# A change to a kernel

A Trainium2 kernel in raw Bass. Each change is traced through the code before it is run; then its result is given, and at the end why.

## The inputs

From the reference program:

~~~python
D_MODEL = 1024
BATCH = 1
SEQ = 512
DEPTH = 2
GRID_W = 64
CTX_LEN = 256
D_SSM = 512
D_FNET = 512
SSM_GROUP = 16
N_SSM_GROUPS = D_SSM // SSM_GROUP
STATE = 64
N_FNET_HEADS = 4
FNET_HEAD = D_FNET // N_FNET_HEADS
D_FF = 2816
N_MOD = 9
EPS = 1e-6
DT_MIN = 1e-3
DT_MAX = 1e-1
POS_BASE = 10000.0
kernel_name = "hybrid_s5_fnet_macaron_adaln_block"
_drawn_inputs = setup_inputs
def setup_inputs(seed: int = 0) -> dict:
    key = jax.random.key(seed)
    ks = jax.random.split(key, 24)
    f32 = jnp.float32
    D = D_MODEL
    G, P, H = N_SSM_GROUPS, STATE, SSM_GROUP
    nrm = lambda k, shape, s: jax.random.normal(k, shape, f32) * s
    n_idx = jnp.arange(P, dtype=f32)
    return {
        "x": nrm(ks[0], (BATCH, SEQ, D), 1.0),
        "c": nrm(ks[1], (BATCH, D), 1.0),
        "ctx": nrm(ks[2], (BATCH, CTX_LEN, D), 1.0),
        "c_ctx": nrm(ks[3], (D,), 1.0),
        "w_ada": nrm(ks[4], (DEPTH, D, N_MOD * D), 0.5 * D ** -0.5),
        "b_ada": nrm(ks[5], (DEPTH, N_MOD * D), 0.01),
        "norm_g": 1.0 + nrm(ks[6], (DEPTH, 6, D), 0.02),
        "ffn1_gu": nrm(ks[7], (DEPTH, D, 2 * D_FF), D ** -0.5),
        "ffn1_down": nrm(ks[8], (DEPTH, D_FF, D), D_FF ** -0.5),
        "ffn2_gu": nrm(ks[9], (DEPTH, D, 2 * D_FF), D ** -0.5),
        "ffn2_down": nrm(ks[10], (DEPTH, D_FF, D), D_FF ** -0.5),
        "w_in": nrm(ks[11], (DEPTH, D, D_SSM + D_FNET), D ** -0.5),
        "w_out": nrm(ks[12], (DEPTH, D_SSM + D_FNET, D), (D_SSM + D_FNET) ** -0.5),
        "ssm_lam_re": -0.5 + nrm(ks[13], (DEPTH, 2, G, P), 0.01),
        "ssm_lam_im": math.pi * n_idx + nrm(ks[14], (DEPTH, 2, G, P), 0.01),
        "ssm_log_dt": jax.random.uniform(ks[15], (DEPTH, 2, G), f32, math.log(DT_MIN), math.log(DT_MAX)),
        "ssm_b_re": nrm(ks[16], (DEPTH, 2, G, P, H), (2 * H) ** -0.5),
        "ssm_b_im": nrm(ks[17], (DEPTH, 2, G, P, H), (2 * H) ** -0.5),
        "ssm_c_re": nrm(ks[18], (DEPTH, 2, G, H, P), 2 ** -0.5),
        "ssm_c_im": nrm(ks[19], (DEPTH, 2, G, H, P), 2 ** -0.5),
        "ssm_d": nrm(ks[20], (DEPTH, D_SSM), 1.0),
        "w_glu": nrm(ks[21], (DEPTH, D_SSM, D_SSM), D_SSM ** -0.5),
        "w_fmix": nrm(ks[22], (DEPTH, N_FNET_HEADS, FNET_HEAD, FNET_HEAD), FNET_HEAD ** -0.5),
    }
def setup_inputs(seed=0):
    import zlib
    import numpy as np
    out = dict(_drawn_inputs(seed))
    spreads = {}
    factors = {'b_ada': 3.746, 'norm_g': 4.388, 'ssm_lam_re': 8.0}
    for name, (base, spread) in spreads.items():
        noise = np.random.default_rng([zlib.crc32(name.encode()), seed]).standard_normal(out[name].shape)
        drawn = base * np.exp(spread * noise) if base else spread * noise
        out[name] = __import__('jax').numpy.asarray(drawn.astype(out[name].dtype))
    for name, factor in factors.items():
        out[name] = (out[name] * factor).astype(out[name].dtype)
    return out
~~~

## The kernel

This version passes the check below. Parts that the changes do not touch are left out, as marked.

~~~python
import math
from contextlib import ExitStack
import numpy as np
import concourse.bass as bass
from concourse import mybir
DEPTH, D, SEQ, CTX = 2, 1024, 512, 256
TOK = SEQ + CTX
FF = 2816
KC = D // 128
FC = FF // 128
NMOD = 9
EPS = 1e-6
# ... lines 13 to 19 left out
CCH = CTX // T8
# ... lines 21 to 29 left out
RIDE = 3
# ... lines 31 to 38 left out
def token_segments(tok0):
    return [(CTX, TOK, LAT)] if tok0 else [(0, CTX, CTXV), (CTX, TOK, LAT)]
def build(nc, x, c, ctx_in, c_ctx, w_ada, b_ada, norm_g, ffn1_gu, ffn1_down, ffn2_gu, ffn2_down, w_in, w_out,
# ... lines 42 to 69 left out
    siluC = keep("siluC", [128, KC, 2])
# ... lines 71 to 95 left out
    adaP = sb("adaP", [128, RIDE * 128], 206)
# ... lines 97 to 132 left out
    za, zb, zc, zd, zp = (sb(n, [128, QT, NCH], 150 + 3 * i) for i, n in enumerate(("za", "zb", "zc", "zd", "zp")))
# ... lines 134 to 138 left out
    ctxCS = sb("ctxCS", [128, 2, 2, CTX], 32)
    seqS = sb("seqS", [128, 4, SEQ], 48)
    PQ = sb("PQ", [128, 2, 6, 2, 128], 122)
    Ws = [sb(f"Ws{q}", [128, 2, QT, 128], kb) for q, kb in enumerate((72, 88, 100, 138))]
    Tz = [sb(f"Tz{q}", [128, QG, 128], kb) for q, kb in enumerate((80, 96, 108, 134))]
# ... lines 144 to 148 left out
    ps = stack.enter_context(nc.psum_tensor("ps", [128, 8, 512], f32))
# ... lines 150 to 155 left out
    x_d = scratch("x_d", [128, KC * TOK])
    raw_ready = [sem(f"raw_ready{i}") for i in range(RAW_SLOTS)]
    w_hi = sem("w_hi")
    w_lo = sem("w_lo")
    w_used = sem("w_used")
    dve_chain, pool_chain = sem("dve_chain"), sem("pool_chain")
    counts = {"dve": 0, "pool": 0}
    def dlink(dve, ins):
        counts["dve"] += 1
        ins.then_inc(dve_chain, 1)
    def dsync(dve):
        dve.wait_ge(dve_chain, counts["dve"])
    def plink(pool, ins):
        counts["pool"] += 1
        ins.then_inc(pool_chain, 1)
        pool.wait_ge(pool_chain, counts["pool"])
    ada_first = [sem(f"ada_first{i}") for i in range(6)]
    ada_ready = [sem("ada_ready0"), sem("ada_ready1")]
    ada_step = sem("ada_step")
    ada_used = sem("ada_used")
    ada_rows = sem("ada_rows")
# ... lines 177 to 182 stand in the diff
    GEN_COUNTS = {"rows": 16 * 4, "ct_ps": 1, "ct": 1, "v_made": PIECES,
                  "w_made": PIECES, "vt_ps": PIECES, "vt": PIECES, "tz_ps": PIECES, "strip_taken": PIECES,
                  "vt_store": 16 * PIECES, "w_store": 16 * PIECES, "e_store": 16 * PIECES, "strip_store": 16 * QP * HC,
                  "fmix_in": 32, "cw_ps": 1, "cw": 1}
    MIX_COUNTS = {"proj_read": 8, "dft": 48, "u_store0": 32, "u_store1": 32, "b_ps": HC, "b_read": HC, "turned": HC,
                  "scanned": HC, "states": HC, "states_im": HC, "pq_ps": HC, "pq": HC, "f_ps": HC, "f_hi": HC, "f_lo": HC,
                  "y_ps": HC, "y_taken": HC, "y_store0": 32, "y_store1": 32, "y_back": 16 * QG, "g_hi": HC, "g_lo": HC,
                  "of_read": 8, "of_ps": 4, "glu_ps": 2, "os_ps": 4, "sig": HC, "gated": HC, "cat_hi": HC, "cat_lo": HC, "o_read": 8,
                  "set_u": 16 * T8, "set_v": 32, "set_e": 32, "set_c": 16 * (1 + T8)}
    down_ready = sem("down_ready")
    gate_read = sem("gate_read")
    up_read = sem("up_read")
    down_read = sem("down_read")
    mid_hi = sem("mid_hi")
    mid_lo = sem("mid_lo")
    sq_y = sem("sq_y")
    sum_y, all_y = sem("sum_y"), sem("all_y")
    ss_y = sem("ss_y")
    sd_y = sem("sd_y")
    rs_y = sem("rs_y")
    bc_y = sem("bc_y")
# ... lines 204 to 212 left out
    h_lo = sem("h_lo")
# ... lines 214 to 246 left out
    y_store = [sem("y_store0"), sem("y_store1")]
    y_back = [sem(f"y_back{q}") for q in range(HC)]
    turned = sem("turned")
    of_read = sem("of_read")
    of_ps = sem("of_ps")
    os_ps = sem("os_ps")
    g_hi = sem("g_hi")
    g_lo = sem("g_lo")
    glu_ps = sem("glu_ps")
    sig = sem("sig")
    gated = sem("gated")
    cat_hi = sem("cat_hi")
    cat_lo = sem("cat_lo")
    o_read = sem("o_read")
    set_u = [sem(f"set_u{q}") for q in range(HC)]
    set_v = [sem("set_v0"), sem("set_v1")]
    set_e = [sem("set_e0"), sem("set_e1")]
    set_c = [sem(f"set_c{q}") for q in range(HC)]
    made = {"ffn": 0, "mix": 0, "post": 0, "pre": 0, "gen": 0, "spill": 0}
    class Section:
        def __init__(self, kind, totals):
# ... lines 268 to 280 stand in the diff
        F.spill = make_spill() if gen else None
        F.slots = 3 if gen else 4
        F.gu = gu[layer].rearrange("(k p) n -> p k n", p=128)
        F.down = down[layer].rearrange("(f p) n -> p f n", p=128)
        return F
    def make_norm(layer, k, tok0, weight, S=None):
        N = Section("post", {})
        N.spill = S.spill if S else None
        N.layer, N.k, N.tok0, N.weight = layer, k, tok0, weight
        return N
    def make_pre(layer, k, tok0):
        N = Section("pre", {})
        N.layer, N.k, N.tok0, N.sq = layer, k, tok0, sq
        N.banks = (4, 5) if k == 1 else (6, 7)
        return N
    def make_mixer(tag, layer, gen):
        nonlocal unit
        M = Section("mix", MIX_COUNTS)
        M.tag, M.layer, M.base = tag, layer, unit
        unit += 8 + 2 + 8
        M.late = [unit + 2]
        M.gen = gen
        M.spill = make_spill()
        M.tok0 = CTX if layer == DEPTH - 1 else 0
        M.c0 = M.tok0 // T8
# ... lines 306 to 317 stand in the diff
    plan.append(("ffn", F2_0, make_norm(0, 2, 0, 0.5), make_pre(1, 0, 0)))
    plan.append(("ffn", F1_1, make_norm(1, 0, 0, 0.5, F1_1), make_pre(1, 1, 0)))
    plan.append(("mix", M1, make_norm(1, 1, CTX, 1.0, M1), make_pre(1, 2, CTX)))
    plan.append(("ffn", F2_1, make_norm(1, 2, CTX, 0.5), None))
    pres = [pre_first] + [p[3] for p in plan[:-1]]
    for p, pre, N in zip(plan, pres, [None] + [p[2] for p in plan]):
        p[1].pre = pre
        pre.after = N
    NU = unit
    s_par, s_dt, s_xin, s_pos, s_id = sem("s_par"), sem("s_dt"), sem("s_xin"), sem("s_pos"), sem("s_id")
    s_exp, s_lam, s_parps, s_parT, s_silu, s_lamps = (sem("s_exp"), sem("s_lam"), sem("s_parps"), sem("s_parT"),
                                                      sem("s_silu"), sem("s_lamps"))
    s_xps, s_xctx, s_red, s_trig = sem("s_xps"), sem("s_xctx"), sem("s_red"), sem("s_trig")
    s_ops, s_ocp, s_out, s_xlat = sem("s_ops"), sem("s_ocp"), sem("s_out"), sem("s_xlat")
    def seg_ps(bank_ctx, bank_lat, vec):
        return ps[:, bank_lat, 0:SEQ] if vec == LAT else ps[:, bank_ctx, 0:CTX]
    def halves(tok0):
        return [(CTX, SEQ)] if tok0 else [(0, TOK // 2), (TOK // 2, TOK // 2)]
    def ps_pair(slot, tok0):
        return ps[:, 2 * slot, 0:SEQ] if tok0 else ps[:, 2 * slot:2 * slot + 2, 0:TOK // 2]
    def sb_pair(t, tok0):
        return t[:, CTX:TOK] if tok0 else t[:, 0:TOK].rearrange("p (h w) -> p h w", h=2)
# ... lines 340 to 346 left out
    def split_hi(act, n):
# ... lines 348 to 350 left out
        if n >= SPLIT_SLOTS:
            act.wait_ge(w_used, n - SPLIT_SLOTS + 1)
# ... lines 353 to 359 left out
    def three(pairs, dst, first, last):
        n = 0
        for wh, wl, xh, xl in pairs:
            for a, b in ((wh, xh), (wh, xl), (wl, xh)):
                ins = nc.tensor.matmul(dst, a, b, start=first and n == 0, stop=last and n == 3 * len(pairs) - 1)
                n += 1
        return ins
    def project(tok0, slot, wpairs, xh, xl, shift=0):
        for i, (t0, w) in enumerate(halves(tok0)):
            t0 -= shift
            ins = three([(a, b, xh[:, k, t0:t0 + w], xl[:, k, t0:t0 + w]) for k, (a, b) in enumerate(wpairs)],
# ... lines 371 to 375 left out
    def first_groups(pe, base, count, pre):
        pe.wait_ge(w_lo, base + count)
        for k in range(KC):
            pe.wait_ge(h_lo, KC * pre.nth + k + 1)
            for u in range(count):
                wh, wl = wtile(base + u)
                for i, (t0, w) in enumerate(halves(pre.tok0)):
                    ins = three([(wh[:, k, :], wl[:, k, :], hH[:, k, t0:t0 + w], hL[:, k, t0:t0 + w])],
                                ps[:, 2 * u + i, 0:w], k == 0, k == KC - 1)
                if k == KC - 1:
                    ins.then_inc(w_used, 1)
    def ffn_sync(sp, F):
        def gate_up(f, i):
            load_unit(sp, F.base + i, F.gu[:, :, f * 128:(f + 1) * 128])
            load_unit(sp, F.base + i + 1, F.gu[:, :, FF + f * 128:FF + (f + 1) * 128])
        gate_up(0, 0)
        gate_up(1, 2)
        for s in range(NPH - 1):
            gate_up(2 * s + 2, 4 + 6 * s)
            gate_up(2 * s + 3, 6 + 6 * s)
            if s == 0 and F.gen:
                gen_sync(sp, F.layer, F)
            for j in range(2):
                load_unit(sp, F.base + 8 + 6 * s + j, F.down[:, 2 * s + j, :])
        for j in range(2):
            load_unit(sp, F.base + 6 * NPH - 2 + j, F.down[:, FC - 2 + j, :])
        if F.gen:
            sp.wait_ge(e_store, F.gen.n0["e_store"] + 16 * PIECES)
            sp.dma_start(fmixW[:], w_fmix[F.layer].rearrange("n p d -> p n d")).then_inc(fmix_in, 16)
# ... lines 405 to 435 stand in the diff
            for j in range(RIDE):
                ins = nc.tensor.matmul(ps[32 * j:32 * j + 2, bank, col:col + 128], siluC[:, k, :],
                                       ada_early[R][:, k, j * 128:(j + 1) * 128], start=k == 0, stop=k == KC - 1)
        ins.then_inc(ada_used, 1)
    def ada_turn(pe, R, bank, col):
        pe.wait_ge(ada_rows, R + 1)
        nc.tensor.transpose(ps[:, bank, col:col + 128], modrow[:], ident[:]).then_inc(ada_turned, 1)
    def take_rows(act, R, bank, col):
        act.wait_ge(ada_used, R + 1)
        if R >= 1:
            act.wait_ge(ada_turned, R)
        else:
            act.wait_ge(s_id, 5)
        for j in range(RIDE):
            ins = nc.scalar.activation(modrow[32 * j:32 * j + 2, :], ps[32 * j:32 * j + 2, bank, col:col + 128], ACT.Copy)
        ins.then_inc(ada_rows, 1)
    def take_turned(act, R, bank, col):
        act.wait_ge(ada_turned, R + 1)
        nc.scalar.activation(modraw[:, R * RIDE:(R + 1) * RIDE, :],
                             ps[:, bank, col:col + 32 * RIDE].rearrange("p (a b) -> p a b", b=32)[:, :, 0:2], ACT.Copy)\
            .then_inc(ada_taken, 1)
    def ada_columns(pe, R, bank, col):
        pe.wait_ge(ada_step, STEPS * (R - FIRST_RIDES + 1))
# ... lines 459 to 462 left out
        ins.then_inc(ada_used, 1)
    def take_columns(act, R, bank, col):
        act.wait_ge(ada_used, R + 1)
        nc.scalar.activation(modraw[:, R * RIDE:(R + 1) * RIDE, :],
                             ps[:, bank, col:col + 2 * RIDE].rearrange("p (a b) -> p a b", b=2), ACT.Copy)\
            .then_inc(ada_taken, 1)
    def tile_slot(F, g):
        return g % F.slots
    def wait_tile(pe, F, g):
        if g < 4:
            pair, part = 0, g
        elif (g - 4) % 12 < 4 and g < 4 + 12 * (NPH - 1):
            pair, part = (g - 4) // 12 + 1, (g - 4) % 12
        else:
            done = 12 * (NPH - 1) if g >= 4 + 12 * (NPH - 1) else 12 * ((g - 4) // 12) + 4
            p, m = min((g - 4) // 12, NPH - 1), g - 4 - done
            pe.wait_ge(down_read, F.n0["down_read"] + KC * (p + 1) + m + 1)
            return
        if part % 2 == 0:
            pe.wait_ge(gate_read, F.n0["gate_read"] + 2 * pair + part // 2 + 1)
# ... lines 483 to 491 stand in the diff
            pe.wait_ge(w_lo, n + 1)
            wh, wl = wtile(n)
            project(F.tok0, tile_slot(F, g), [(wh[:, k, :], wl[:, k, :]) for k in range(KC)], hH, hL).then_inc(w_used, 1)
        def down(i, g, p, between=None):
            n = F.base + i
            pe.wait_ge(w_lo, n + 2)
            pe.wait_ge(mid_lo, F.n0["mid_lo"] + 2 * p + 2)
# ... lines 499 to 505 stand in the diff
                                ps[:, 2 * tile_slot(F, g + m) + h, 0:w], True, True)
                if m < KC - 1:
                    ins.then_inc(down_ready, 1)
                if m == 3 and between:
                    between()
            ins.then_inc(w_used, 2)
        first_groups(pe, F.base, 3, pre)
# ... lines 513 to 520 stand in the diff
                gen_columns(pe, F.gen)
            if piece is not None:
                gen_lags(pe, F.gen, piece)
        down(6 * NPH - 2, 4 + 12 * (NPH - 1), NPH - 1)
        if F.gen:
            head_weights(pe, F.gen)
    def head_weights(pe, S):
        pe.wait_ge(fmix_in, S.n0["fmix_in"] + 32)
        pe.wait_ge(strip_taken, S.n0["strip_taken"] + PIECES)
        for n in range(HC):
            for a in range(2):
                col = (n % 2) * 256 + a * 128
                ins = nc.tensor.matmul(ps[:, 6 + n // 2, col:col + 128], headDft[:, a, :], fmixW[:, n, :], start=True,
                                       stop=True)
# ... lines 535 to 568 stand in the diff
            split_hi(act, F.base + 8 + 6 * s + 3)
            split_hi(act, F.base + 9 + 6 * s + 3)
            if F.gen and s == 0:
                gen_take_columns(act, F.gen)
            if piece is not None:
                gen_take_lags(act, F.gen, piece)
        for m in range(KC):
            square_y(act, N, F, m)
    def ffn_vector(dve, F):
        for m in range(KC):
            nc.vector.memset(yT[:, m, F.tok0:TOK], 0.0).then_inc(down_read, 1)
        def up(i, g, f):
            dve.wait_ge(w_used, F.base + i + 1)
            dve.wait_ge(gate_read, F.n0["gate_read"] + f + 1)
            if f >= 2:
                dve.wait_ge(mid_hi, F.n0["mid_hi"] + f - 1)
                dve.wait_ge(mid_lo, F.n0["mid_lo"] + f - 1)
            nc.vector.tensor_tensor(sb_pair(midF[:, f % 2, :], F.tok0), ps_pair(tile_slot(F, g), F.tok0),
                                    sb_pair(sgate[:, f % 2, :], F.tok0), ALU.mult).then_inc(up_read, 1)
            split_lo(dve, F.base + i + 3)
# ... lines 589 to 598 stand in the diff
                    dve.wait_ge(w_used, F.base + i + 2)
# ... lines 600 to 624 stand in the diff
        return quarter_scratch(t, layer, q, n)[:, :, d * QP:(d + 1) * QP, :]
    def gen_sync(sp, l, F):
        sp.wait_ge(x_spill, 16 * F.spill)
        sp.wait_ge(h_lo, KC * F.pre.nth + KC)
        for i, (bt, ct) in enumerate(((b_re, c_re), (b_im, c_im))):
            sp.dma_start(brow[:, i], bt[l].rearrange("d (q g) p h -> (g p) (d q) h", g=2)).then_inc(rows, 16)
            sp.dma_start(crow[:, i], ct[l].rearrange("d (q g) h p -> (g h) (d q) p", g=8)).then_inc(rows, 16)
    def gen_columns(pe, S):
        pe.wait_ge(rows, S.n0["rows"] + 16 * 4)
        idv = ident[:].rearrange("r (a g h) -> r g a h", a=QP, g=2)
        for i in range(2):
            for b in range(2 * HC):
                for g2 in range(2):
                    ins = nc.tensor.matmul(ps[g2 * NST:(g2 + 1) * NST, 6 + i, b * NST:(b + 1) * NST], crow[:, i, b, :],
                                           idv[:, g2], start=True, stop=True)
        ins.then_inc(ct_ps, 1)
    def gen_take_columns(act, S):
        act.wait_ge(ct_ps, S.n0["ct_ps"] + 1)
        nc.scalar.activation(CTr[:].rearrange("p t h -> p (t h)"), ps[:, 6, :], ACT.Copy)
        nc.scalar.activation(CTi[:].rearrange("p t h -> p (t h)"), ps[:, 7, :], ACT.Copy, scale=-1.0).then_inc(ct, 1)
    def gen_turn(pe, S, i):
# ... lines 646 to 659 left out
    def gen_lags(pe, S, i):
# ... lines 661 to 663 left out
        def lag_term(c0, c1, a, dd, rhs, first, last):
            for p in range(QP):
                for g2 in range(2):
                    half = slice(g2 * NST, (g2 + 1) * NST)
                    ins = nc.tensor.matmul(ps[32 * p:32 * p + 32, 6 + g2, c0:c1], Bw[half, a, dd, p, :], rhs(half, a, dd, p),
                                           start=first, stop=last)
# ... lines 670 to 694 left out
    def spill_x(pool, S, pre):
        if pre.after:
            wait_x(pool, pre.after, POOL_CHUNKS[-1])
            wait_x(pool, pre.after, DVE_CHUNKS[-1])
# ... lines 699 to 703 left out
        pool.wait_ge(h_lo, KC * pre.nth + KC)
    def reload_x(pool):
        pool.dma_start(xT[:].rearrange("p k t -> p (k t)"), x_d).then_inc(x_back, 16)
    def gen_pool(pool, F):
        l, S = F.layer, F.gen
        tt = nc.gpsimd.tensor_tensor
        spill_x(pool, F, F.pre)
# ... lines 711 to 719 left out
        for a, b, o, op in ((0, 1, BbR, ALU.subtract), (1, 0, BbI, ALU.add)):
# ... lines 721 to 741 left out
        def state_in(i):
# ... lines 743 to 747 left out
            spread(gV, (BbR, BbI), k0, k1, d * NPAIR + q * QP, (ALU.subtract, ALU.add), v_made)
        def state_out(i):
# ... lines 750 to 762 left out
            spread(gW, (CTr, CTi), k0, k1, d * NPAIR + q * QP, (ALU.add, ALU.subtract), w_made)
            pool.wait_ge(w_made, S.n0["w_made"] + i + 1)
            pool.dma_start(piece_of(W_d, l, i, 128), gW[:]).then_inc(w_store, 16)
        def skip_lag(q):
# ... lines 767 to 770 left out
            at = strip[:, :, 112:128]
            plink(pool, tt(at, at, dterm[:], ALU.add))
# ... lines 773 to 775 left out
        def phases(i):
# ... lines 777 to 782 left out
            for j in range(NPIV):
# ... lines 784 to 793 left out
                plink(pool, tt(EG[:, 1, :, n:n + w], a, b, ALU.add))
            pool.dma_start(piece_of(E_d, l, i, NCH), EG[:]).then_inc(e_store, 16)
        def pivots():
            for j in range(NPIV - 1):
# ... lines 798 to 802 left out
                plink(pool, tt(pt[:, 3], pt[:, 0], pt[:, 0], ALU.add))
                plink(pool, tt(pt[:, 0], pt[:, 2], pt[:, 2], ALU.mult))
                plink(pool, tt(pt[:, 1], pt[:, 3], pt[:, 3], ALU.mult))
                plink(pool, tt(pt[:, 0], pt[:, 0], pt[:, 1], ALU.add))
                plink(pool, nc.gpsimd.tensor_scalar(pt[:, 0], pt[:, 0], -0.5, 1.5, ALU.mult, ALU.add))
# ... lines 808 to 822 left out
    def y_ready(eng, S, m):
        if S.tag.startswith("f"):
            eng.wait_ge(down_read, S.n0["down_read"] + KC * NPH + m + 1)
        else:
            eng.wait_ge(o_read, S.n0["o_read"] + m + 1)
    def add_squares(pool, N):
        for m in range(1, KC - 1):
            pool.wait_ge(sq_y, KC * N.nth + m + 1)
            ins = nc.gpsimd.tensor_tensor(sumY[:, N.tok0:TOK], (sq[:, 0] if m == 1 else sumY)[:, N.tok0:TOK],
                                          sq[:, m, N.tok0:TOK], ALU.add)
# ... lines 833 to 835 left out
    def add_last_squares(dve, N):
        dve.wait_ge(sum_y, N.nth + 1)
        dve.wait_ge(sq_y, KC * N.nth + KC)
        nc.vector.tensor_tensor(sumY[:, N.tok0:TOK], sumY[:, N.tok0:TOK], sq[:, KC - 1, N.tok0:TOK], ALU.add)\
# ... lines 840 to 842 left out
    def wait_x(eng, N, m):
        if m in POOL_CHUNKS:
            eng.wait_ge(x_new_pool, len(POOL_CHUNKS) * N.nth + POOL_CHUNKS.index(m) + 1)
        else:
            eng.wait_ge(x_new, len(DVE_CHUNKS) * N.nth + DVE_CHUNKS.index(m) + 1)
    def add_to_x(eng, engine, N, m, done):
        engine.tensor_tensor(xT[:, m, N.tok0:TOK], xT[:, m, N.tok0:TOK], tmpN[:, m % 2, N.tok0:TOK], ALU.add)\
# ... lines 850 to 853 left out
    def post_pool(pool, N):
        wait_back(pool, N)
        for m in POOL_CHUNKS:
            pool.wait_ge(y_norm, KC * N.nth + m + 1)
# ... lines 858 to 863 left out
    def spread_matmuls(pe, bank_ctx, bank_lat, tok0):
        for b in range(tok0 // 128, TOK // 128):
            bank, col = (bank_ctx, b * 128) if b < 2 else (bank_lat, b * 128 - CTX)
# ... lines 867 to 869 left out
    def post_tensor(pe, N, S):
        pe.wait_ge(all_y, N.nth + 1)
        stat_matmuls(pe, 0, N.tok0).then_inc(ss_y, 1)
        pe.wait_ge(rs_y, N.nth + 1)
        spread_matmuls(pe, 2, 3, N.tok0).then_inc(bc_y, 1)
    def pre_tensor(pe, N):
        for m in range(KC):
            pe.wait_ge(sq_x, KC * N.nth + m + 1)
# ... lines 878 to 881 left out
    def root(act, bank, tok0, nth, ready, done):
        b = tok0 // 128
        act.wait_ge(ready, nth + 1)
# ... lines 885 to 888 left out
    def post_scalar(act, N, S):
        for n in S.late:
            split_hi(act, n)
        root(act, 0, N.tok0, N.nth, ss_y, sd_y)
# ... lines 893 to 896 left out
    def pre_scalar(act, N):
        act.wait_ge(ss_x, N.nth + 1)
# ... lines 899 to 901 left out
    def add_shift(act, N):
        for m in range(KC):
            act.wait_ge(h_tmp, KC * N.nth + m + 1)
# ... lines 905 to 908 left out
    def mod_chunk(layer, i):
        at = (layer * NMOD + i) * KC
        return modraw[:, at:at + KC, :], adaB[:, at:at + KC].unsqueeze(2).broadcast_to([128, KC, 2])
    def g_chunk(layer, i):
        at = (layer * 6 + i) * KC
        return gT[:, at:at + KC].unsqueeze(2).broadcast_to([128, KC, 2])
    def coef_post(dve, N):
        a, b = mod_chunk(N.layer, 3 * N.k + 2)
        dlink(dve, nc.vector.tensor_tensor(coefP[:], a, b, ALU.add))
        dsync(dve)
        dlink(dve, nc.vector.scalar_tensor_tensor(coefP[:], coefP[:], N.weight, g_chunk(N.layer, 2 * N.k + 1),
                                                  ALU.mult, ALU.mult))
    def coef_pre(dve, N):
        a, b = mod_chunk(N.layer, 3 * N.k + 1)
        dlink(dve, nc.vector.tensor_tensor(coefA[:], a, b, ALU.add))
        dsync(dve)
        dlink(dve, nc.vector.scalar_tensor_tensor(coefA[:], coefA[:], 1.0, g_chunk(N.layer, 2 * N.k), ALU.add, ALU.mult))
        a, b = mod_chunk(N.layer, 3 * N.k)
        dlink(dve, nc.vector.tensor_tensor(coefS[:], a, b, ALU.add))
    def post_vector(dve, N, S):
# ... lines 929 to 933 left out
        dve.wait_ge(sd_y, N.nth + 1)
        nc.vector.reciprocal(rstd[:, b:6], sumsq[:, b:6]).then_inc(rs_y, 1)
        dve.wait_ge(bc_y, N.nth + 1)
        wait_back(dve, N)
        dsync(dve)
        for m in range(KC):
# ... lines 940 to 945 left out
            if m in DVE_CHUNKS:
                dve.wait_ge(y_norm, KC * N.nth + m + 1)
                add_to_x(dve, nc.vector, N, m, x_new)
    def inverse_x(dve, N):
        dve.wait_ge(sd_x, N.nth + 1)
        nc.vector.reciprocal(rmsX[:, N.tok0:TOK], rmsX[:, N.tok0:TOK]).then_inc(rs_x, 1)
    def pre_vector(dve, N):
        dve.wait_ge(rs_x, N.nth + 1)
        dsync(dve)
        def rest(m):
            dve.wait_ge(h_hi, KC * N.nth + m + 1)
            for t0, t1, v in token_segments(N.tok0):
                ins = nc.vector.scalar_tensor_tensor(hL[:, m, t0:t1], tmpN[:, m % 2, t0:t1], coefS[:, m, v:v + 1],
                                                     hH[:, m, t0:t1].bitcast(f32), ALU.add, ALU.subtract)
            ins.then_inc(h_lo, 1)
        for m in range(KC):
            if m >= 2:
                dve.wait_ge(h_lo, KC * N.nth + m - 1)
# ... lines 964 to 970 left out
    def quarter_scratch(t, layer, q, n):
        return t[layer, q].rearrange("p (a t c) -> p a t c", a=2, t=QT, c=n)
# ... lines 973 to 977 left out
    def mix_sync(sp, M, pre):
        l = M.layer
# ... lines 980 to 983 left out
        units = [wi[:, :, m * 128:(m + 1) * 128] for m in range(8)]
        units += [wo[:, HC:, wide[j]] for j in range(3)] + [wg[:, :, wide[j]] for j in range(2)] + [wo[:, HC:, wide[3]]]
        units += [wo[:, 0:HC, wide[j]] for j in range(4)]
        def load_units(first, last):
            for i in range(first, last):
                load_unit(sp, M.base + i, units[i])
# ... lines 990 to 1012 left out
        load_waits(sp, M.gen)
        sp.wait_ge(w_used, M.base)
# ... lines 1015 to 1018 left out
        sp.wait_ge(h_lo, KC * pre.nth + KC)
# ... lines 1020 to 1033 left out
        sp.wait_ge(w_used, M.base + 8)
# ... lines 1035 to 1052 left out
    def mix_pool(pool, M, pre):
        tt = nc.gpsimd.tensor_tensor
        spill_x(pool, M, pre)
        for q in range(HC):
# ... lines 1057 to 1062 left out
            for d, j0, j1, cols in STATE_SEGS:
                ts = slice(d * QP, (d + 1) * QP)
                ins = tt(im[:, ts, cols], im[:, ts, cols], zp[:, ts, j0:j1], ALU.add)
# ... lines 1066 to 1074 left out
    def half_k(pe, M, i, n, cols, k0, waits=None):
        wh, wl = wtile(M.base + n, 256)
        for h, (t0, w) in enumerate(halves(M.tok0)):
# ... lines 1078 to 1083 left out
    def mix_tensor(pe, M, pre):
        l, tok0, c0 = M.layer, M.tok0, M.c0
        first_groups(pe, M.base, 2, pre)
        def proj(m):
# ... lines 1088 to 1090 left out
            project(tok0 if m >= HC else 0, m % 2, [(wh[:, k, :], wl[:, k, :]) for k in range(KC)], hH, hL)\
                .then_inc(w_used, 1)
        def state_inputs(q):
# ... lines 1094 to 1097 left out
            else:
                pe.wait_ge(cw, M.gen.n0["cw"] + 1)
# ... lines 1100 to 1119 left out
        def tokens(n):
# ... lines 1121 to 1127 left out
            for v, bank, w, blocks in ((LAT, bl, SEQ, range(2, 6)), (CTXV, bc, CTX, range(b0, 2))):
                todo = [(b, a) for b in blocks for a in range(2)]
                for k, (b, a) in enumerate(todo):
# ... lines 1131 to 1176 left out
        def fourier_half(m):
# ... lines 1178 to 1180 left out
            elif m < 4:
# ... lines 1182 to 1187 left out
            if m % 2:
                ins.then_inc(w_used, 1)
            else:
                ins.then_inc(of_ps, 1)
        def gate(m):
            i, n = 6 + m, 11 + m // 2
            wait_out(pe, M, i - 4)
            if m == 0:
                pe.wait_ge(g_lo, M.n0["g_lo"] + HC)
            pe.wait_ge(w_lo, M.base + n + 1)
            ins = half_k(pe, M, i, n, slice((m % 2) * 128, (m % 2) * 128 + 128), 0)
            if m % 2:
                ins.then_inc(w_used, 1)
            else:
                ins.then_inc(glu_ps, 1)
        def state_half(m):
# ... lines 1204 to 1208 left out
            if m % 2:
                ins.then_inc(w_used, 1)
# ... lines 1211 to 1214 left out
        for m in range(HC):
            gate(m)
# ... lines 1217 to 1220 left out
    def wait_out(eng, M, i):
        if i < 6:
            eng.wait_ge(of_read, M.n0["of_read"] + i + 1)
        elif i < 10:
            eng.wait_ge(sig, M.n0["sig"] + i - 5)
        elif i < 12:
# ... lines 1227 to 1235 left out
    def token_ps(M, n, v):
        bc, bl = token_banks(M, n)
        return ps[:, bl, 0:SEQ] if v == LAT else ps[:, bc, 0:CTX]
    def out_done(eng, M, m, units, even, count):
        if m % 2:
            eng.wait_ge(w_used, M.base + units + m // 2 + 1)
# ... lines 1242 to 1245 left out
    def mix_scalar(act, M, N):
        l, tok0, c0 = M.layer, M.tok0, M.c0
        T = TOK - tok0
        act.wait_ge(cw_ps, M.gen.n0["cw_ps"] + 1)
        nc.scalar.activation(CW[:].rearrange("p n a d -> p (n a d)"), ps[:, 6:8, :].rearrange("p b c -> p (b c)"),
                             ACT.Copy).then_inc(cw, 1)
        def proj(m):
            act.wait_ge(w_used, M.base + m + 1)
# ... lines 1254 to 1328 left out
        def take_fourier(m):
            i, n = (m, 8 + m // 2) if m < 6 else (4 + m, 13)
            if m % 2:
                act.wait_ge(w_used, M.base + n + 1)
# ... lines 1333 to 1337 left out
        def gate(m):
            n = 11 + m // 2
            if m % 2:
                act.wait_ge(w_used, M.base + n + 1)
            else:
                act.wait_ge(glu_ps, M.n0["glu_ps"] + m // 2 + 1)
            dst = sg2[:, m, 0:T]
            if not tok0:
                dst = dst.rearrange("p (h w) -> p h w", h=2)
            nc.scalar.activation(dst, ps_pair(out_tile(6 + m), tok0), ACT.Sigmoid).then_inc(sig, 1)
            if m % 2:
                split_hi(act, M.base + n + 3)
        def cat(m):
            act.wait_ge(gated, M.n0["gated"] + m + 1)
            if m == 0:
                act.wait_ge(w_used, M.base + 13)
# ... lines 1354 to 1365 left out
        for m in range(HC):
            gate(m)
# ... lines 1368 to 1377 left out
    def mix_vector(dve, M, pre):
        l, tok0, c0 = M.layer, M.tok0, M.c0
# ... lines 1380 to 1389 left out
        def turn(q):
# ... lines 1391 to 1402 left out
            dlink(dve, tt(za[:], za[:], zi, ALU.add))
            tt(zc[:], zc[:], zr, ALU.subtract).then_inc(turned, 1)
        def scan(q):
# ... lines 1406 to 1409 left out
            for t in range(QT):
                col = L0 + (t // QP) * NPAIR + q * QP + t % QP
                decay = r8[:, col:col + 1].broadcast_to([128, NCH])
                dlink(dve, nc.vector.tensor_tensor_scan(zb[:, t, :], decay, za[:, t, :], 0.0, ALU.mult, ALU.add))
                ins = nc.vector.tensor_tensor_scan(zd[:, t, :], decay, zc[:, t, :], 0.0, ALU.mult, ALU.add)
# ... lines 1415 to 1458 left out
        def add_half(m):
            if m % 2:
                dve.wait_ge(w_used, M.base + 15 + m // 2)
# ... lines 1462 to 1465 left out
            at = sb_pair(yT[:, m, :], tok0)
            tt(at, ps_pair(out_tile(12 + m), tok0), at, ALU.add).then_inc(o_read, 1)
# ... lines 1468 to 1507 left out
    def start_pool(pool):
# ... lines 1509 to 1516 left out
        plink(pool, nc.gpsimd.tensor_tensor(mask[:], ident[:, 0:GH], ident[:, 32:32 + GH], ALU.add))
        plink(pool, nc.gpsimd.tensor_tensor(mask[:], mask[:], ident[:, 64:64 + GH], ALU.add))
        plink(pool, nc.gpsimd.tensor_tensor(mask[:], mask[:], ident[:, 96:96 + GH], ALU.add))
        for R in range(FIRST_RIDES):
# ... lines 1521 to 1525 left out
    def start_tensor(pe):
# ... lines 1527 to 1537 left out
        for m in range(KC):
# ... lines 1539 to 1541 left out
            for b in range(6):
                bank, col = (2 * (m % 2), b * 128) if b < 2 else (2 * (m % 2) + 1, b * 128 - CTX)
# ... lines 1544 to 1551 left out
        for R in range(FIRST_RIDES):
# ... lines 1553 to 1557 left out
        ada_turn(pe, FIRST_RIDES - 1, 4 + (FIRST_RIDES - 1) % 2, 128 * ((FIRST_RIDES - 1) // 2))
    def start_scalar(act):
# ... lines 1560 to 1567 left out
        for v in range(2):
            nc.scalar.activation(siluC[:, :, v], ps[:, 6, 384 + 8 * v:392 + 8 * v], ACT.Silu).then_inc(s_silu, 1)
# ... lines 1570 to 1575 left out
        for m in range(KC):
            act.wait_ge(s_xps, m + 1)
            nc.scalar.activation(xT[:, m, 0:CTX], ps[:, 2 * (m % 2), 0:CTX], ACT.Copy).then_inc(s_xctx, 1)
# ... lines 1579 to 1583 left out
        for R in range(FIRST_RIDES):
# ... lines 1585 to 1587 left out
        take_turned(act, FIRST_RIDES - 1, 4 + (FIRST_RIDES - 1) % 2, 128 * ((FIRST_RIDES - 1) // 2))
    def start_vector(dve):
        tt, ts_, stt = nc.vector.tensor_tensor, nc.vector.tensor_scalar, nc.vector.scalar_tensor_tensor
# ... lines 1591 to 1598 left out
        d(ts_(lt[:, 1, :], ang, 1.0 / TWO_PI, MAGIC, ALU.mult, ALU.add))
        d(ts_(lt[:, 1, :], lt[:, 1, :], MAGIC, None, ALU.subtract))
        d(stt(lt[:, 2, :], lt[:, 1, :], -PI_A, ang, ALU.mult, ALU.add))
        d(stt(lt[:, 2, :], lt[:, 1, :], -PI_B, lt[:, 2, :], ALU.mult, ALU.add))
        d(stt(lt[:, 2, :], lt[:, 1, :], -PI_C, lt[:, 2, :], ALU.mult, ALU.add))
        ts_(lt[:, 2, :], lt[:, 2, :], 3.1415925, -3.1415925, ALU.min, ALU.max).then_inc(s_red, 1)
        for m in range(KC):
# ... lines 1606 to 1613 left out
            tt(xT[:, m, CTX:TOK].rearrange("p (r c) -> p r c", c=GRID_W),
               ps[:, 2 * (m % 2) + 1, 0:SEQ].rearrange("p (r c) -> p r c", c=GRID_W), pos, ALU.add).then_inc(s_xlat, 1)
# ... lines 1616 to 1619 left out
        d(ts_(cs, t0, -2.0, 1.0, ALU.mult, ALU.add))
# ... lines 1621 to 1624 left out
        def product(o_r, o_i, ar, ai, br, bi):
# ... lines 1626 to 1630 left out
            d(tt(o_i, t2, t3, ALU.add))
# ... lines 1632 to 1635 left out
        d(ts_(lt[:, 10, :], LkR[:, 1, :], -1.0, None, ALU.add))
        dlink(dve, tt(t0, lr, lr, ALU.mult))
        d(tt(t1, li, li, ALU.mult))
        d(tt(t0, t0, t1, ALU.add))
        d(nc.vector.reciprocal(lt[:, 11, :], t0))
        dlink(dve, ts_(lt[:, 12, :], li, -1.0, None, ALU.mult))
# ... lines 1642 to 1650 left out
        d(tt(t0, t0, t1, ALU.add))
        d(ts_(t0, t0, -0.5, 1.5, ALU.mult, ALU.add))
# ... lines 1653 to 1659 left out
        dve.wait_ge(ada_taken, 2 * KC // RIDE + 1)
        coef_pre(dve, pres[0])
        pre_vector(dve, pres[0])
    def end_tensor(pe, N):
        wait_x(pe, N, POOL_CHUNKS[-1])
        wait_x(pe, N, DVE_CHUNKS[-1])
        for b in range(4):
            if b >= 2:
                pe.wait_ge(s_ocp, b - 1)
            for m in range(KC):
                bank = 4 + 2 * (b % 2) + m // 4
                ins = nc.tensor.transpose(ps[:, bank, (m % 4) * 128:(m % 4) * 128 + 128],
                                          xT[:, m, CTX + b * 128:CTX + (b + 1) * 128], ident[:])
# ... lines 1673 to 1684 left out
    with stack:
        block = stack.enter_context(nc.Block())
        @block.sync
        def _(sp):
            start_sync(sp)
            for (kind, S, _, _), pre in zip(plan, pres):
                (ffn_sync if kind == "ffn" else lambda e, s: mix_sync(e, s, pre))(sp, S)
            end_sync(sp)
        @block.gpsimd
        def _(pool):
            start_pool(pool)
            for (kind, S, N, nxt), pre in zip(plan, pres):
                if kind == "mix":
                    mix_pool(pool, S, pre)
                elif S.gen:
# ... lines 1700 to 1703 left out
        def _(pe):
            start_tensor(pe)
            for (kind, S, N, nxt), pre in zip(plan, pres):
                (ffn_tensor if kind == "ffn" else mix_tensor)(pe, S, pre)
# ... lines 1708 to 1724 left out
        def _(dve):
            start_vector(dve)
            for (kind, S, N, nxt), pre in zip(plan, pres):
                if kind == "ffn":
                    ffn_vector(dve, S)
                else:
                    mix_vector(dve, S, pre)
# ... lines 1732 to 1736 left out
_INS = ['x', 'c', 'ctx', 'c_ctx', 'w_ada', 'b_ada', 'norm_g', 'ffn1_gu', 'ffn1_down', 'ffn2_gu', 'ffn2_down',
        'w_in', 'w_out', 'ssm_lam_re', 'ssm_lam_im', 'ssm_log_dt', 'ssm_b_re', 'ssm_b_im', 'ssm_c_re', 'ssm_c_im',
        'ssm_d', 'w_glu', 'w_fmix']
def shape_tables():
# ... lines 1741 to 1754 left out
    cc, sc = dft(CTX)
# ... lines 1756 to 1760 left out
def kernel(**inputs):
# ... lines 1762 to 1765 left out
    tables = {k: np.ascontiguousarray(v, dtype=np.float32) for k, v in shape_tables().items()}
# ... lines 1767 to 1774 left out
~~~

## The check

Each version is built for the chip and then run in the instruction-level simulator with its race detector on. The run must end, and the outputs must be finite and agree with the reference within bounds. A version can fail by a data race, a semaphore race, a deadlock, NaN or inf, wrong values, a read of memory that it has not written, or a refusal by the build. The simulator fills memory that was never written with NaN and refuses most reads of bytes that still belong to an earlier tile.

## Change 1, to the kernel above

~~~diff
--- before.py
+++ after.py
@@ -177,6 +177,7 @@
     ada_turned = sem("ada_turned")
     ada_taken = sem("ada_taken")
     unit = 0
+    STEPS = 2 * KC
     NPH = FC // 2
     FFN_COUNTS = {"down_ready": (KC - 1) * NPH, "gate_read": FC, "up_read": FC, "down_read": KC * (NPH + 1),
                   "mid_hi": FC, "mid_lo": FC}
@@ -268,13 +269,32 @@
             self.n0 = {n: made[kind] * totals[n] for n in totals}
             self.nth = made[kind]
             made[kind] += 1
+    HOOK_SHARES = (4, 4, 4, 4) + (1,) * KC
+    LEAD_SHARES = (0, 0, 2, 4)
+    def share_after(s, hook):
+        if s < 0:
+            return sum(LEAD_SHARES[:hook + 1])
+        return sum(LEAD_SHARES) + s * sum(HOOK_SHARES) + sum(HOOK_SHARES[:hook + 1])
+    def share_before_unit(s, i):
+        return share_after(s, i - 1) if i else share_after(s, -1)
+    LAST_SHARE = share_before_unit(NPH - 2, 3)
+    def steps_due(n_rides, share):
+        return min(STEPS * n_rides, STEPS * n_rides * share // LAST_SHARE)
+    def place_rides(rides):
+        units = [(s, i) for s in range(NPH - 1) for i in range(4)]
+        at = {}
+        for k, R in enumerate(rides):
+            at[next(u for u in units if steps_due(len(rides), share_before_unit(*u)) >= STEPS * (k + 1) and u not in at)] = R
+        return at
     def make_spill():
         made["spill"] += 1
         return made["spill"]
-    def make_ffn(tag, layer, gu, down, tok0, ride0, gen):
+    def make_ffn(tag, layer, gu, down, tok0, rides, gen):
         nonlocal unit
         F = Section("ffn", FFN_COUNTS)
-        F.tag, F.layer, F.tok0, F.ride0, F.base = tag, layer, tok0, ride0, unit
+        F.tag, F.layer, F.tok0, F.base = tag, layer, tok0, unit
+        F.rides = rides
+        F.ride_of = place_rides(rides)
         unit += 6 * (FC // 2)
         F.late = [unit + 1, unit + 2]
         F.gen = Section("gen", GEN_COUNTS) if gen else None
@@ -306,12 +326,12 @@
         return M
     pre_first = make_pre(0, 0, 0)
     pre_first.sq = sq_first
-    F1_0 = make_ffn("f10", 0, ffn1_gu, ffn1_down, 0, 8, True)
+    F1_0 = make_ffn("f10", 0, ffn1_gu, ffn1_down, 0, range(8, 22), True)
     M0 = make_mixer("m0", 0, F1_0.gen)
-    F2_0 = make_ffn("f20", 0, ffn2_gu, ffn2_down, 0, 28, False)
-    F1_1 = make_ffn("f11", 1, ffn1_gu, ffn1_down, 0, None, True)
+    F2_0 = make_ffn("f20", 0, ffn2_gu, ffn2_down, 0, range(22, 34), False)
+    F1_1 = make_ffn("f11", 1, ffn1_gu, ffn1_down, 0, range(34, 48), True)
     M1 = make_mixer("m1", 1, F1_1.gen)
-    F2_1 = make_ffn("f21", 1, ffn2_gu, ffn2_down, CTX, None, False)
+    F2_1 = make_ffn("f21", 1, ffn2_gu, ffn2_down, CTX, range(0), False)
     plan = []
     plan.append(("ffn", F1_0, make_norm(0, 0, 0, 0.5, F1_0), make_pre(0, 1, 0)))
     plan.append(("mix", M0, make_norm(0, 1, 0, 1.0, M0), make_pre(0, 2, 0)))
@@ -405,31 +425,28 @@
             sp.dma_start(headDft[:], dft_head).then_inc(fmix_in, 16)
     RIDES = NMOD * KC // RIDE
     FIRST_RIDES = 8
-    FFN_RIDES = 20
     def ada_source(layer, ride_in_layer):
         return w_ada[layer].rearrange("(k p) n -> p k n", p=128)[:, :, bass.ds(ride_in_layer * (RIDE * 128), RIDE * 128)]
     def ada_dma(act, R):
         act.wait_ge(ada_used, R - 1)
         act.dma_start(adaW[:, R % 2, :, :], ada_source(*divmod(R, RIDES))).then_inc(ada_ready[R % 2], 16)
-    STEPS = 2 * KC
-    def ada_steps(dve, R, first, last):
+    def ada_step_of(dve, R, i):
         before = STEPS * (R - FIRST_RIDES)
         w = adaW[:, R % 2]
-        stt, ts_ = nc.vector.scalar_tensor_tensor, nc.vector.tensor_scalar
-        for i in range(first, last):
-            k, v = i // 2, 1 - i % 2
-            needed = before + (i if i < 4 else i - 1)
-            if needed:
-                dve.wait_ge(ada_step, needed)
-            if i == 0:
-                dve.wait_ge(ada_ready[R % 2], 16 * ((R - FIRST_RIDES) // 2 + 1))
-                ins = ts_(adaP[:], w[:, 0], siluC[:, 0, 0:1], None, ALU.mult)
-            elif i == 1:
-                ins = ts_(w[:, 0], w[:, 0], siluC[:, 0, 1:2], None, ALU.mult)
-            else:
-                at = w[:, 1 - v]
-                ins = stt(at, w[:, k], siluC[:, k, v:v + 1], adaP[:] if i == 3 else at, ALU.mult, ALU.add)
-            ins.then_inc(ada_step, 1)
+        k, v = i // 2, 1 - i % 2
+        needed = before + (i if i < 4 else i - 1)
+        if needed:
+            dve.wait_ge(ada_step, needed)
+        if i == 0:
+            dve.wait_ge(ada_ready[R % 2], 16 * ((R - FIRST_RIDES) // 2 + 1))
+            ins = nc.vector.tensor_scalar(adaP[:], w[:, 0], siluC[:, 0, 0:1], None, ALU.mult)
+        elif i == 1:
+            ins = nc.vector.tensor_scalar(w[:, 0], w[:, 0], siluC[:, 0, 1:2], None, ALU.mult)
+        else:
+            at = w[:, 1 - v]
+            ins = nc.vector.scalar_tensor_tensor(at, w[:, k], siluC[:, k, v:v + 1], adaP[:] if i == 3 else at, ALU.mult,
+                                                 ALU.add)
+        ins.then_inc(ada_step, 1)
     def ada_ride(pe, R, bank, col):
         pe.wait_ge(ada_first[R % 6], 16 * (R // 6 + 1))
         for k in range(KC):
@@ -483,9 +500,14 @@
         else:
             pe.wait_ge(up_read, F.n0["up_read"] + 2 * pair + part // 2 + 1)
     def ffn_tensor(pe, F, pre):
-        def gate_up(i, g, ride):
+        ride_in = {4 + 12 * s + i: R for (s, i), R in F.ride_of.items()}
+        def free_tile(g):
             if g >= F.slots:
                 wait_tile(pe, F, g - F.slots)
+            if g - F.slots in ride_in:
+                pe.wait_ge(ada_taken, ride_in[g - F.slots] + 1)
+        def gate_up(i, g, ride):
+            free_tile(g)
             if ride is not None:
                 ada_columns(pe, ride, 2 * tile_slot(F, g), TOK // 2)
             n = F.base + i
@@ -499,7 +521,7 @@
             (ah, al), (bh, bl) = wtile(n), wtile(n + 1)
             s0 = (2 * p) % 4
             for m in range(KC):
-                wait_tile(pe, F, g + m - F.slots)
+                free_tile(g + m)
                 for h, (t0, w) in enumerate(halves(F.tok0)):
                     ins = three([(ah[:, m, :], al[:, m, :], midH[:, s0, t0:t0 + w], midL[:, s0, t0:t0 + w]),
                                  (bh[:, m, :], bl[:, m, :], midH[:, s0 + 1, t0:t0 + w], midL[:, s0 + 1, t0:t0 + w])],
@@ -513,8 +535,7 @@
         gate_up(3, 3, None)
         for s in range(NPH - 1):
             for i in range(4):
-                ride = F.ride0 + 2 * s + i // 2 if F.ride0 is not None and i % 2 == 0 else None
-                gate_up(4 + 6 * s + i, 4 + 12 * s + i, ride)
+                gate_up(4 + 6 * s + i, 4 + 12 * s + i, F.ride_of.get((s, i)))
             piece = s - 1 if F.gen and 1 <= s <= PIECES else None
             down(8 + 6 * s, 8 + 12 * s, s, None if piece is None else lambda: gen_turn(pe, F.gen, piece))
             if F.gen and s == 0:
@@ -535,34 +556,37 @@
         ins.then_inc(cw_ps, 1)
     def ffn_scalar(act, F, N):
         def next_ride(R):
-            if R < F.ride0 + FFN_RIDES:
+            if R in F.rides:
                 ada_dma(act, R)
-        if F.ride0 is not None:
-            act.wait_ge(h_lo, KC * F.pre.nth + KC)
-            next_ride(F.ride0)
-            next_ride(F.ride0 + 1)
-        def gate(i, g, f, ride):
-            act.wait_ge(w_used, F.base + i + 1)
+        def take_ride(g, ride):
             if ride is not None:
                 take_columns(act, ride, 2 * tile_slot(F, g), TOK // 2)
                 next_ride(ride + 2)
+        if F.rides:
+            act.wait_ge(h_lo, KC * F.pre.nth + KC)
+            next_ride(F.rides[0])
+            next_ride(F.rides[0] + 1)
+        def gate(i, g, f, ride):
+            act.wait_ge(w_used, F.base + i + 1)
+            take_ride(g, ride)
             if f >= 2:
                 act.wait_ge(up_read, F.n0["up_read"] + f - 1)
             nc.scalar.activation(sb_pair(sgate[:, f % 2, :], F.tok0), ps_pair(tile_slot(F, g), F.tok0), ACT.Silu)\
                 .then_inc(gate_read, 1)
             split_hi(act, F.base + i + 3)
-        def up(i, f):
+        def up(i, g, f, ride):
+            take_ride(g, ride)
             act.wait_ge(up_read, F.n0["up_read"] + f + 1)
             nc.scalar.activation(midH[:, f % 4, F.tok0:TOK], midF[:, f % 2, F.tok0:TOK], ACT.Copy).then_inc(mid_hi, 1)
             split_hi(act, F.base + i + 3)
         for j in range(2):
             gate(2 * j, 2 * j, j, None)
-            up(2 * j + 1, j)
+            up(2 * j + 1, 2 * j + 1, j, None)
         for s in range(NPH - 1):
             for j in range(2):
-                i, f = 4 + 6 * s + 2 * j, 2 + 2 * s + j
-                gate(i, 4 + 12 * s + 2 * j, f, None if F.ride0 is None else F.ride0 + 2 * s + j)
-                up(i + 1, f)
+                i, g, f = 4 + 6 * s + 2 * j, 4 + 12 * s + 2 * j, 2 + 2 * s + j
+                gate(i, g, f, F.ride_of.get((s, 2 * j)))
+                up(i + 1, g + 1, f, F.ride_of.get((s, 2 * j + 1)))
             piece = s - 1 if F.gen and 1 <= s <= PIECES else None
             if piece is not None:
                 gen_take_turned(act, F.layer, F.gen, piece)
@@ -589,10 +613,14 @@
             dve.wait_ge(mid_hi, F.n0["mid_hi"] + f + 1)
             nc.vector.tensor_tensor(midL[:, f % 4, F.tok0:TOK], midF[:, f % 2, F.tok0:TOK],
                                     midH[:, f % 4, F.tok0:TOK].bitcast(f32), ALU.subtract).then_inc(mid_lo, 1)
-        def down(i, g, p, ride=None):
+        def ada_until(s, hook):
+            if not F.rides:
+                return
+            n = len(F.rides)
+            for step in range(steps_due(n, share_after(s, hook - 1)), steps_due(n, share_after(s, hook))):
+                ada_step_of(dve, F.rides[step // STEPS], step % STEPS)
+        def down(i, g, p):
             for m in range(KC):
-                if ride is not None:
-                    ada_steps(dve, ride, KC + m, KC + m + 1)
                 if m < KC - 1:
                     dve.wait_ge(down_ready, F.n0["down_ready"] + 7 * p + m + 1)
                 else:
@@ -600,25 +628,24 @@
                 dve.wait_ge(down_read, F.n0["down_read"] + 8 * p + m + 1)
                 nc.vector.tensor_tensor(sb_pair(yT[:, m, :], F.tok0), ps_pair(tile_slot(F, g + m), F.tok0),
                                         sb_pair(yT[:, m, :], F.tok0), ALU.add).then_inc(down_read, 1)
+                if p < NPH - 1:
+                    ada_until(p, 4 + m)
             if p < NPH - 1:
                 split_lo(dve, F.base + i + 3)
                 split_lo(dve, F.base + i + 4)
         for j in range(2):
-            if F.ride0 is not None:
-                ada_steps(dve, F.ride0, j * KC, (j + 1) * KC)
             split_lo(dve, F.base + 2 * j + 3)
+            ada_until(-1, 2 * j)
             up(2 * j + 1, 2 * j + 1, j)
+            ada_until(-1, 2 * j + 1)
         for s in range(NPH - 1):
-            more = F.ride0 is not None and s < NPH - 2
-            if F.ride0 is not None:
-                ada_steps(dve, F.ride0 + 2 * s + 1, 0, STEPS)
             for j in range(2):
                 i, g, f = 4 + 6 * s + 2 * j, 4 + 12 * s + 2 * j, 2 + 2 * s + j
-                if j and more:
-                    ada_steps(dve, F.ride0 + 2 * s + 2, 0, KC)
                 split_lo(dve, F.base + i + 3)
+                ada_until(s, 2 * j)
                 up(i + 1, g + 1, f)
-            down(8 + 6 * s, 8 + 12 * s, s, F.ride0 + 2 * s + 2 if more else None)
+                ada_until(s, 2 * j + 1)
+            down(8 + 6 * s, 8 + 12 * s, s)
         down(6 * NPH - 2, 4 + 12 * (NPH - 1), NPH - 1)
     def piece_of(t, layer, i, n):
         q, d = divmod(i, 2)
~~~

### Trace

1. The hunks, in order.
- H1: `STEPS = 2 * KC` (16) moves up.
- H2: adds `share_after`, `LAST_SHARE`, `steps_due`, `place_rides`; `make_ffn` takes `rides` and builds `F.ride_of`.
- H3: rides become 8..21 (f10), 22..33 (f20), 34..47 (f11), none (f21); before, 8..27 and 28..47.
- H4: `ada_steps` becomes `ada_step_of`, with the same body; touches `adaW`, `adaP`, `ada_step`, `ada_ready`.
- H5: PE `free_tile` adds a wait on `ada_taken`; rides may sit in any unit `(s, i)`, PSUM bank `2 * tile_slot`, column 384.
- H6: PE `down` uses `free_tile`.
- H7: PE takes its ride from `ride_of`.
- H8: ACT `take_ride` runs in `gate` and now also in `up`; `ada_dma` is limited to `F.rides`.
- H9, H10: DVE `ada_until` spreads the steps over hooks.

2. Shares. NPH = 11, s = 0..9, and the hooks sum to 24. `share_after(-1, -1)` sums `[:0]` = 0; the lead hooks give 0, 0, 2, 6. `share_after(s, -1)` = 6+24s, which equals `share_after(s-1, 11)`, so the step ranges join without a gap. `share_before_unit(s, i)` = 6+24s+4i, and LAST_SHARE = 6+216+8+4 = 234 = `share_after(9, 2)`. All steps are issued by hook (9,2); later hooks are capped by `min`.

3. Placement, n = 14 (224 steps). Ride k needs 224·share//234 ≥ 16(k+1), so share ≥ 16.71(k+1): 17, 34, 51, 67, 84, 101, 117, 134, 151, 168, 184, 201, 218, 234. Unit shares are 6, 10, 14, 18 | 30, 34, 38, 42 | 54.. | 78.. | 102.. | 126.. | 150.. | 174.. | 198.. | 222..234. Units: (0,3), (1,1), (2,0), (3,0), (3,2), (4,0), (5,0), (5,2), (6,1), (7,0), (7,3), (8,1), (9,0), (9,3). For n = 12 the need is 19.5(k+1): (1,0), (1,3), (2,2), (3,0), (4,0), (5,0), (5,3), (6,2), (7,1), (8,0), (9,0), (9,3). `next` always finds a unit, the order is increasing, and no two rides are adjacent. Empty `rides` gives `{}`.

4. Deadlock, PE against DVE? PE at unit (s,i) runs `pe.wait_ge(ada_step, STEPS * (R - FIRST_RIDES + 1))`. The steps it needs are issued by hook (s,i-1), or by the down hooks of s-1. DVE order is `split_lo`, hook 0, `up` (waits for unit 1), hook 1, `split_lo`, hook 2, `up` (unit 3), hook 3. Ride 8 at (0,3) needs 16 steps; hook 2 brings 17 and precedes the `up` that waits for unit 3. Ride 9 at (1,1) needs hook 0, ahead of `up` for unit 1. PE's `down(s-1)` precedes unit (s,0), so the down hooks are reachable. No cycle arises here.

5. Deadlock through `ada_ready`? Step 0 of ride R waits for its load, which ACT issues in `take_ride` of R-2, after `ada_used ≥ R-1`. Step 0 of ride 10 is step 32, issued when due reaches 33, at share 38, hook (1,1); ride 8 was taken at (0,3). Ride 11 starts at due 49, share 52, down hook of s = 1, after ride 9 at (1,1). Ride 12 starts at due 65, share 70, hook (2,3), after ride 10 at (2,0). Tight case: ride 13 starts at due 81, share 86, hook (3,1); ride 11 sits at (3,0), and ACT's `gate` there needs only unit (3,0) and earlier `up_read`. In general a ride's first step comes no earlier than the completion hook of R-1, which lies past the unit of R-2. The first step of all is at lead hook 2, after the opening `next_ride` calls. The `ada_ready` count `(R-8)//2 + 1` still holds, since rides are consecutive: ride 22 is the eighth even load, 128.

6. `ada_dma` at section starts: `ada_used ≥ R-1` for ride 23 needs 22, met by ride 21 of f10. For ride 35 it needs 34, met by ride 33. `adaW[R % 2]` is reloaded only after PE finished ride R-2, whose columns waited for all its steps. `adaP` reuse across rides is ordered by `needed = before`.

7. Rides in up tiles: does ACT read a bank that PE or DVE is using? In `gate`, `act.wait_ge(w_used, F.base + i + 1)` stands before `take_ride`, so the projection is complete. In the new `up`, `take_ride(g, ride)` comes first, and its only wait is `act.wait_ge(ada_used, R + 1)`. PE runs `ada_columns(pe, ride, 2 * tile_slot(F, g), TOK // 2)`, increments `ada_used`, then `project` writes `ps[:, 2*slot + h, 0:384]` of the same slot. Ride 8: g = 7, slots = 3, slot 1, bank 2. ACT reads `ps[:, 2, 384:390]` on 128 partitions while PE's matmuls write `ps[:, 2, 0:384]`. PE waits only on `w_lo` between the two; the `ada_taken` wait comes at g+3. DVE's `up` then reads banks 2 and 3 after `w_used` and `gate_read`, where `gate_read` precedes the take on ACT, so nothing orders that read against the take either. The Trainium skill, "PSUM — Partial Sum Buffer", states that two engines on one bank and quadrant at once collide, disjoint columns and read against read included. The bytes are disjoint, but the bank is shared with no semaphore between the accesses. This is a bank conflict, first at (0,3) of f10.

8. Deadlines of `modraw`. Ride R holds chunks 3R..3R+2; `mod_chunk(layer, i)` spans (9·layer+i)·8 onwards. After f10, chunks up to 65 exist: post k=0 needs 16..23, pre k=1 needs 24..39, the mixer's post 40..47, pre k=2 48..63. All are covered. After f20, up to 101: post k=2 needs 64..71, layer 1 pre k=0 needs 72..87. After f11, up to 143: post needs 88..95, pre k=1 96..111. Every chunk is written a section ahead or within the section.

9. Is the DVE read of `modraw` ordered after the take? After f11, pre k=1 needs rides 32..37; ride 37 sits at (3,0) in `gate`, ahead of a `gate_read` increment that DVE waits on. The calls of `coef_post` and `coef_pre` after the FFN are left out; the last ride's take is also covered by `free_tile` in the downs that DVE follows.

10. New memory conflict in f11? `adaP` sits at 206 and f10 already combines rides with `gen`, as f11 now does; the placement of `adaW` is left out. The opening wait on `h_lo` applies to f11 through `if F.rides`.

11. `free_tile`: ride 21 at g = 115 is awaited at g = 118, inside `down(…, 116, 9)`; ACT's take needs only `ada_used`, so the wait is met. `ada_taken` counts one per ride in order.

12. Weighing. The schedule builds and no cycle was found. The one fault is step 7: ACT's read of bank `2 * tile_slot` (bank 2 for ride 8) is unordered against PE's projection writes and DVE's read in the same bank, for every ride in an odd unit. The forecast is a PSUM bank conflict at ride 8.

Verdict before the run: it fails with a data race (chance of passing: 14 in 100).

### Result

The version failed with a data race.

~~~text
PsumBankConflict: PSUM bank conflict (core 0): Activation READ(ps) and the earlier PE WRITE(ps) both use PSUM bank 2, partitions 0-31, and nothing orders them: the earlier instruction is PE instruction #630 and engine Activation is only synchronized with PE instructions through #612.
Prior Instruction I-4423 :  PE Matmult out=[dt.float32@ps_set+1024:[[4096, 128], [1, 384]]] in=[dt.float32r@hH_50_set+3840:[[6144, 128], [1, 384]], dt.float32r@wL_54_set+1664:[[3072, 128], [1, 128]]] start_tensor_calc=False stop_tensor_calc=False tile_size=(128, 128) tile_position=(0, 0) 
Current Instruction I-19746 : ACT Activation wait:S[ada_used]>=9 out=[dt.float32@modraw_55_set+48:[[288, 128], [1, 6]]] in=[dt.float32@ps_set+1408:[[4096, 128], [1, 6]], 0, 1, 0] func=ActivationFunctionType.Copy  update:S[ada_taken]++1
~~~

## Trying a fix

Step 7 found this fault: `ada_used`>=9 is ride 8's take, reading bank 2 at byte 1408 beside PE #630, a projection matmul ordered only through #612. The take must follow both that projection and DVE's read; the `up_read` wait supplies both, `w_used` only the first.

~~~diff
--- before.py
+++ after.py
@@ -576,6 +576,6 @@
             split_hi(act, F.base + i + 3)
         def up(i, g, f, ride):
+            act.wait_ge(up_read, F.n0["up_read"] + f + 1)
             take_ride(g, ride)
-            act.wait_ge(up_read, F.n0["up_read"] + f + 1)
             nc.scalar.activation(midH[:, f % 4, F.tok0:TOK], midF[:, f % 2, F.tok0:TOK], ACT.Copy).then_inc(mid_hi, 1)
             split_hi(act, F.base + i + 3)
~~~

DVE increments `up_read` after its wait on this unit's `w_used` and its own bank read, so the take follows both. PE's reuse still waits for `ada_taken`. The next load is issued later, but DVE reaches that `up` before it starts ride + 2, so no cycle arises. A second fault may hide in the unprinted placement of `adaW` in f11 or the unprinted calls of `coef_post` and `coef_pre`; f10 and f20 used the same scheme, which makes either unlikely. Chance of passing: 85 in 100.

The patched version passed the check.

The pass confirms the order for takes in up tiles, in the simulator only, as the patched version was not run on a chip. The try's "at byte 1408" is false: `ps_set+1408` counts fp32 elements, 1024 + 384, which is byte 5632. The patch cures the fault: a take no longer overlaps that unit's projection and DVE's read, and the load that follows the take is issued after them too. The forecast guessed at unprinted lines. `gate` needs no mending.

## Why change 1 failed

The deciding rule is from the Trainium skill, "PSUM — Partial Sum Buffer": two engines on one bank and quadrant at once collide, disjoint columns included. Before the change rides sat only in gate tiles, where `act.wait_ge(w_used, F.base + i + 1)` precedes the take and no other engine reads the tile. A chip would be harmed where the accesses overlap in time: an error status and wrong reads (not run).

The trace in hindsight. Step 7 decided it, and its second conflict, ACT's take against DVE's read of the same bank, is ordered in the patched version too. The message named only the conflict with PE.

Steps 9 and 10 rested on left-out lines; the pass of the patched version supports them, with steps 4 and 5, for the simulator only.

To carry over. When a change lets a PSUM access run at a new call site, list the waits that stood before it at the old site and check that every other engine's access to that bank and quadrant, in other columns too, is still ordered against it.
